# A change to a kernel

A Trainium2 kernel in raw Bass. Each change is traced through the code before it is run; then its result is given, and at the end why.

## The inputs

From the reference program:

~~~python
D_MODEL = 1024
BATCH = 1
SEQ = 512
DEPTH = 2
N_MIXERS = 2
N_LAYERS_A = (DEPTH + 1) // 2
N_LAYERS_B = DEPTH // 2
EPS = 1e-6
N_MOD = 6
MLA_HEADS = 16
Q_LORA = 512
KV_LORA = 256
QK_NOPE = 64
QK_ROPE = 32
V_HEAD = 64
ROPE_THETA = 10000.0
Q_BLOCK = 128
MASK_VALUE = -1e30
GDN_HEADS = 8
GDN_DK = 128
GDN_DV = 128
CONV_K = 4
CHUNK = 64
D_FF = 2816
N_EXPERTS = 8
TOP_K = 2
D_FF_EXPERT = 1408
MLA_IN = Q_LORA + KV_LORA + QK_ROPE
GDN_QKV = 2 * GDN_HEADS * GDN_DK + GDN_HEADS * GDN_DV
GDN_IN = GDN_QKV + GDN_HEADS * GDN_DV + 2 * GDN_HEADS
DEPTH_2 = 1
HEAD_DIM = 64
N_BRANCHES = 4
BRANCH_WIDTH = 256
RWKV_HEADS = 4
RWKV_WIDTH = RWKV_HEADS * HEAD_DIM
RWKV_DECAY_RANK = 64
RWKV_ICL_RANK = 64
RWKV_GATE_RANK = 128
RWKV_DECAY_SCALE = 0.606531
RWKV_LN_EPS = 64e-5
RWKV_COLS = 3 * RWKV_WIDTH + RWKV_DECAY_RANK + RWKV_ICL_RANK + RWKV_GATE_RANK
DIL_PATTERNS = ((128, 1), (512, 4), (2048, 16))
DIL_GROUPS = 3
DIL_HEADS_PER_GROUP = 4
DIL_QKV = DIL_HEADS * HEAD_DIM
def setup_inputs(seed=0):
    out = dict(first_inputs(seed))
    for name, value in second_inputs(seed + 1).items():
        if name != "x":
            out[name + "_2"] = value
    return out
def setup_inputs(seed=0):
    import zlib
    import numpy as np
    out = dict(_drawn_inputs(seed))
    spreads = {}
    factors = {'mla_q_norm': 6.69}
    for name, (base, spread) in spreads.items():
        noise = np.random.default_rng([zlib.crc32(name.encode()), seed]).standard_normal(out[name].shape)
        drawn = base * np.exp(spread * noise) if base else spread * noise
        out[name] = __import__('jax').numpy.asarray(drawn.astype(out[name].dtype))
    for name, factor in factors.items():
        out[name] = (out[name] * factor).astype(out[name].dtype)
    return out
~~~

## The kernel

This version passes the check below. Parts that the changes do not touch are left out, as marked.

~~~python
import math
from contextlib import ExitStack
import numpy as np
import concourse.bass as bass
from concourse import mybir
F32 = mybir.dt.float32
F32R = mybir.dt.float32r
I32 = mybir.dt.int32
ALU = mybir.AluOpType
ACT = mybir.ActivationFunctionType
AX = mybir.AxisListType.X
S = 512
P = 128
NEG = -1e30
FE = 1408
TILES = [-(-min(512, 1024 // (r + 1)) // 128) for r in range(8)]
BASE = [128 * sum(TILES[:r]) for r in range(8)]
ROWS = 128 * sum(TILES)
# ... lines 19 to 34 left out
    for _, k0, kc, m0, mw in pieces(K, M):
# ... lines 36 to 63 left out
    half = 16
# ... lines 65 to 186 left out
MUL, ADD, SUB, MAX, MIN = ALU.mult, ALU.add, ALU.subtract, ALU.max, ALU.min
GT, EQ = ALU.is_gt, ALU.is_equal
def stream():
# ... lines 190 to 193 left out
    def c(n):
        for _ in range(n):
            out.append(cond.pop(0))
# ... lines 197 to 211 left out
    turn = 0
# ... lines 213 to 245 left out
        self.h, self.name, self.core = nc.alloc_semaphore("s_" + name), name, core
        self.n, self.at, self.known, self.joined = 0, {}, known.get(name), 0
    def up(self, *events, by=1):
        self.n += by
        for e in events:
            self.at[(self.core.side, e) if self.core.side else e] = self.n
        return self.h, by
# ... lines 253 to 258 left out
        if not self.core.side and (1, event) in self.at:
# ... lines 260 to 268 left out
    def now(self):
        return self, self.n
class Seq:
    def __init__(self, eng):
        self.do, self.seen = eng, {}
    def wait_ge(self, *marks):
        for sem, value in marks:
            if value > self.seen.get(sem.name, 0):
                self.do.wait_ge(sem.h, value)
                self.seen[sem.name] = value
def tt(e, out, x, y, op):
    return e.do.tensor_tensor(out, x, y, op)
def ts(e, out, x, c0, c1, *ops):
    return e.do.tensor_scalar(out, x, c0, c1, *ops)
def stt(e, out, x, c, y, op0, op1):
    return e.do.scalar_tensor_tensor(out, x, c, y, op0, op1)
def act(e, out, x, f, **kw):
    return e.do.activation(out, x, f, **kw)
def free(use):
    return "free", use
# ... lines 289 to 291 left out
    def __init__(self, key, src, n, rs, gain, shift, dst, ring, src_ok, rs_ok, gain_ok=(), dst_ok=(), ring_ok=()):
        self.key, self.src, self.n, self.rs, self.gain, self.shift, self.dst, self.ring = key, src, n, rs, gain, shift, dst, ring
        self.src_ok, self.rs_ok, self.gain_ok, self.dst_ok, self.ring_ok = src_ok, rs_ok, gain_ok, dst_ok, ring_ok
class Core:
# ... lines 296 to 300 left out
        self.side = 0
        self.P, self.A, self.V, self.G = (self.sem(n) for n in ("matmuls", "scalar", "vector", "pool"))
        self.L = [self.sem(f"load{i}") for i in range(NST)]
# ... lines 304 to 307 left out
        self.place = {(n, i): k for k, (n, i, _) in enumerate(self.list)}
# ... lines 309 to 313 left out
        self.sent = 0
        self.expert = None
        self.use = {}
        self.prev = [None] * 8
        self.rot, self.turn = list(range(8)), 0
        self.memory()
    def sem(self, name):
        s = Sem(self.nc, name, self.known, self)
        self.sems.append(s)
        return s
    def at(self, name, shape, tile, dt=F32):
        return self.nc.alloc_sbuf_tensor_at(name, shape, dt, offset=BASE_SBUF + -(-int(tile * TILE) // 32) * 32)
    def memory(self):
        nc = self.nc
        self.ps = [nc.psum_tensor(f"ps{i}", [P, 512], F32).__enter__() for i in range(8)]
# ... lines 329 to 334 left out
        self.mod = [small[:, o + 48 * i:o + 48 * i + 48] for i in range(2)]
        self.col = small[:, o + 96:o + 160]
        self.cond = small[:, o + 160:o + 168]
        self.spare = small[:, o + 168:4096]
        self.heads = [(0, PRM[0][1]), (PRM[0][1], sum(w for _, w in PRM[0:3])), (n, n + sum(v.shape[1] for v in list(cst.values())[0:5]))]
        self.prm, o = {}, 0
# ... lines 341 to 354 left out
        self.sq = self.at("sq", [P, 512], 44)[:, :]
        part = self.at("part", [P, 2, 256], 45)
        self.part = [part[:, i, :] for i in range(2)]
    def c(self, n):
        return self.cst[n]
    def take(self, use, at=None):
        if at is None:
            at = self.rot[self.turn % len(self.rot)]
            self.turn += 1
        before, self.prev[at], self.use[self.side, use] = self.prev[at], use, at
        marks = [s(free(before)) for s in (self.A, self.V) if s.has(free(before))] if before else []
        assert marks or not before or self.A.known is None, (use, before)
        return self.ps[at], marks
    def bank(self, use):
        at = self.side, use
        return self.ps[self.use.get(at, self.known.get("use", {}).get(at, 0))]
    def banks(self, order):
        self.rot, self.turn = list(order), 0
    def size(self, i):
        name, n, _ = self.list[i]
        _, k0, kc, m0, mw = self.parts[name][n]
        return k0, kc, m0, mw
    def sync_load(self, upto):
        s = self.s
        while self.sent < min(upto, len(self.list)):
# ... lines 380 to 391 left out
            if name[:3] in ("gu1", "dn1"):
                src = self.d[name[:3]].rearrange("(e f) -> e f", e=8)[bass.DynSlice(self.expert[int(name[4:])], 1), off:off + P * w]
                src = src.rearrange("e (p n) -> (e p) n", p=P)
            else:
                src = self.d[name][off:off + P * w].rearrange("(p n) -> p n", p=P)
            s.do.dma_start(self.stage(i)[:, 0:w], src).then_inc(*self.load(i).up(i, by=16))
    def staging(self):
        self.slot, self.had, last, k, pool = [], [], {s: None for s in range(FIRST)}, FIRST, list(range(NST))
        self.opens, end = {}, None
        for i, (name, n, _) in enumerate(self.list):
# ... lines 402 to 419 left out
    def load(self, i):
        return (self.L + self.E + self.M)[self.slot[i]]
# ... lines 422 to 427 left out
        _, kc, _, mw = self.size(i)
# ... lines 429 to 432 left out
        _, kc, _, mw = self.size(i)
# ... lines 434 to 453 left out
        for j, half in list(self.due("a", name, n, more))[:halves]:
# ... lines 455 to 457 left out
        for j, half in list(self.due("v", name, n, more))[:halves]:
# ... lines 459 to 461 left out
        _, kc, _, mw = self.size(i)
# ... lines 463 to 465 left out
    def pe_gemm(self, key, name, ids, X, ok, at=(None, None), lead=1):
        p = self.p
        Xh, Xl = X
        KB = WSHAPE[name][0] // P
        got, ids = {}, list(ids)
        for first in [ids[0:lead]] + [[n] for n in ids[lead:]]:
            todo = []
            for n in first:
                i = self.place[name, n]
                k0, kc, m0, mw = self.size(i)
                if k0 == 0:
                    got.update({m0 + m: self.take((key, m0 + m), at[m]) for m in range(mw)})
                todo += [(n, i, m, kk) for m in range(mw) for kk in range(kc)]
            if first == ids[0:lead]:
                todo.sort(key=lambda o: (0, o[3]) if o[3] < 3 else (o[1], o[3]))
            for step, (n, i, m, kk) in enumerate(todo):
                k0, kc, m0, mw = self.size(i)
                hi, lo, wt = self.halved(i)
                q, (ps, vacant) = k0 + kk, got[m0 + m]
                wa, wb = hi[:, kk, m * P:(m + 1) * P], lo[:, kk, m * P:(m + 1) * P]
                if q == 0:
                    p.wait_ge(*vacant)
                p.wait_ge(wt(kk), *ok(q))
                self.mm(ps[:, :], wa, Xh[:, q, :], q == 0, False)
                self.mm(ps[:, :], wa, Xl[:, q, :], False, False)
                z = self.mm(ps[:, :], wb, Xh[:, q, :], False, q == KB - 1)
                if kk == kc - 1:
                    last = not any(o[0] == n for o in todo[step + 1:])
                    z.then_inc(*self.P.up(*([(key, m0 + m)] if q == KB - 1 else []), *([("w", i)] if last else [])))
                yield
# ... lines 496 to 512 left out
    def mm(self, out, lhsT, rhs, start=True, stop=True):
        return self.p.do.matmul(out, lhsT, rhs, start=start, stop=stop, skip_group_check=True)
# ... lines 515 to 517 left out
        v, V = self.v, self.V
# ... lines 519 to 531 left out
        use = ("mod", i, c)
        if (0, use) not in self.use:
# ... lines 534 to 539 left out
        ps = self.mod_bank(i, c)
# ... lines 541 to 548 left out
        ps = self.mod_bank(i, c)
# ... lines 550 to 555 left out
    def dve_mod(self, i, c, n=None):
        v, cols = self.v, slice(8 * c, 8 * c + 8)
        for o in range(4):
            v.wait_ge(self.P(("ada", i, 4 * c + o)))
        use = ("mod", i, c)
# ... lines 561 to 568 left out
    def gain(self, i, which):
        o = (i * 2 + (which > 0)) * 8
        return self.col[:, o:o + 8]
# ... lines 572 to 576 left out
        a, A = self.a, self.A
# ... lines 578 to 581 left out
        act(a, dst, dst, ACT.Exp, scale=-0.5, **kw).then_inc(*A.up(event))
    def pe_total(self, use, src, mark, ones=None, more=None):
        ps, vacant = self.take(use)
        ones = self.c("ones") if ones is None else ones
# ... lines 586 to 593 left out
    def dve_norm(self, N, after=None):
        v, V = self.v, self.V
# ... lines 596 to 613 left out
    def act_norm(self, N, after=None):
        a, A = self.a, self.A
# ... lines 616 to 640 left out
    def dve_add(self, key, m, src, g, mark, done=(), i=0, which=0):
        v, V = self.v, self.V
# ... lines 643 to 645 left out
        v, V = self.v, self.V
# ... lines 647 to 657 left out
class Mla:
    def mla(self):
        L = Space()
        L.X = tuple(self.at(n, [P, 8, 512], o, F32R) for n, o in (("xhi", 46), ("xlo", 54)))
        L.XK = tuple(t[:, 4:6, :] for t in L.X)
        L.V, L.O = self.at("mlav", [P, 4, 1024], 62), self.at("mlao", [P, 4, 1024], 70)
        L.raw = L.O[:, :, :].rearrange("p a b -> p (a b)").rearrange("p (m n) -> p m n", n=512)
        L.cs = self.at("rope", [P, 2, 512], 78)
        L.q = [self.at("mlaq", [96, 4, 512], 80)[:, i, :] for i in range(1)]
        q, k = self.at("mlaqh", [96, 4, 512], 80), self.at("mlakh", [96, 4, 512], 84)
        L.q, L.k = [q[:, i, :] for i in range(4)], [k[:, i, :] for i in range(4)]
        L.kr, L.tab = self.at("krope", [96, 512], 88)[:, :], self.at("tab", [P, 512], 89)[:, :]
        t, b, pt = self.at("tmp", [P, 4, 512], 90), self.at("prob", [P, 5, 512], 94), self.at("probt", [P, 4, 512], 99)
        L.tmp, L.sl, L.pt = [t[:, i, :] for i in range(4)], [b[:, i, :] for i in range(5)], [pt[:, i, :] for i in range(4)]
        L.rs, L.rq = L.sl[0], L.pt[0]
        L.XE = tuple(self.at(n, [P, 2, 512], o, F32R) for n, o in (("xkhi", 95), ("xklo", 97)))
        L.cols = [self.spare[:, 8 * i:8 * i + 8] for i in range(6)]
        L.scale = 96.0 ** -0.5
        L.raw_ok = lambda m: self.V(("win", "raw", m))
        L.n1 = Norm("n1", lambda m: self.x[:, m, :], 8, L.rs, self.gain(0, 0), self.mod[0][:, 0:8], L.X, L.tmp,
                    lambda m: [self.Dx("x")], [self.A("rs1")], [self.V(("n1", "gain"))],
                    (), [self.P(("sqx", 7))])
        L.nq = Norm("nq", lambda m: L.raw[:, m, :], 4, L.rq, self.prm["qn"], None, L.X, L.tmp,
                    lambda m: [L.raw_ok(m)], [self.A("rsq")], (), [self.P(("win", 6))], [self.V("krope"), self.P("sumq")])
        L.nk = Norm("nk", lambda m: L.raw[:, 4 + m, :], 2, L.rs, self.prm["kvn"], None, L.XE, [L.raw[:, 6, :], L.raw[:, 7, :]],
                    lambda m: [L.raw_ok(4 + m)], [self.A("rsk")])
# ... lines 684 to 694 left out
    def mla_pe(self, L):
        p, P_, A, V = self.p, self.P, self.A, self.V
        p.wait_ge(self.Dh[2]("constants head"))
        ps, vacant = self.take("sqx")
# ... lines 699 to 705 left out
        for step, _ in enumerate(self.pe_gemm("win", "win", (2, 0, 1, 3), L.X, self.normed("n1"))):
# ... lines 707 to 711 left out
        for _ in self.mla_project(L, 0):
# ... lines 713 to 722 left out
        def turn(n):
            w = (units[n][1] + 1) * P
            ps, vacant = self.take(("t", n))
            p.wait_ge(*vacant, A(("e", n)))
            for c in range(0, w, P):
                z = self.tr(ps[:, c:c + P], L.sl[n % 5][:, c:c + P])
            z.then_inc(*P_.up(("t", n)))
# ... lines 730 to 759 left out
        for _ in self.pe_gemm("wo", "wo", range(4), L.X, lambda q: [V(("ot", "l", q))]):
            pass
    def mla_act(self, L):
        a, A, P_, V = self.a, self.A, self.P, self.V
# ... lines 764 to 867 left out
        self.last_square = L.tmp[1], A(("wo", "q", 7))
    def rope_angles(self, L):
        v, V, A = self.v, self.V, self.A
# ... lines 871 to 1005 left out
class Ffn:
# ... lines 1007 to 1113 left out
    def ffn0_act(self, L):
# ... lines 1115 to 1120 left out
        def between(e, j):
# ... lines 1122 to 1124 left out
            elif 0 < n <= len(blank):
                a0 = blank[n - 1]
# ... lines 1127 to 1186 left out
    def ffn2_dve(self, L):
# ... lines 1188 to 1195 left out
        for m in range(8):
            y = L.acc[:, m, :]
            stt(v, y, y, self.prm["fpost"][:, m:m + 1], self.bank("f2sum")[:, :], MUL, MUL).then_inc(*V.up(("f2", "n", m)))
# ... lines 1199 to 1206 left out
class Gdn:
    LEVELS = (2, 4, 8, 16, 32, 64)
    def gdn(self):
# ... lines 1210 to 1239 left out
        self.banks(range(7))
        L.rounds = self.gdn_rounds()
        self.gdn_pe(L)
        self.gdn_act(L)
        self.gdn_dve(L)
# ... lines 1245 to 1251 stand in the diff
        self.gdn_out_pool(L)
        self.fence = [s.now() for s in (self.P, self.A, self.V, self.G)]
        self.x_ok = [self.V(("go", "x", 7))]
    def gdn_in_pe(self, L):
        p, P_, A = self.p, self.P, self.A
        self.pe_total("xs3", self.sq, self.V(("f0", "t", 6)), more=self.last_square)
        for _ in self.pe_gemm("gin", "gin", range(16), L.X, self.normed("n3"), lead=2):
            pass
# ... lines 1260 to 1269 left out
        self.mm(ps[:, 32:64], self.c("ones"), L.sm(1)).then_inc(*P_.up("gsum"))
    def gdn_in_act(self, L):
# ... lines 1272 to 1276 left out
        for n in range(16):
            self.act_ahead("gin", max(n, 1))
            for m in (2 * n, 2 * n + 1):
# ... lines 1280 to 1288 left out
                act(a, L.pad[m % 3][:, 4:516], self.bank(use)[:, :], ACT.Copy).then_inc(*A.up(free(use), ("padded", m)))
# ... lines 1290 to 1294 left out
        act(a, L.tmp[0][0:16, :], self.bank(("gba", 0))[0:16, :], ACT.Copy).then_inc(*A.up(free(("gba", 0)), "ba"))
        a.wait_ge(V("softplus"))
        act(a, L.sm(2), L.sm(2), ACT.Exp).then_inc(*A.up())
        a.wait_ge(A.now())
        act(a, L.sm(2), L.sm(2), ACT.Ln, bias=1.0).then_inc(*A.up("softplus"))
        act(a, L.sm(10)[:, 0:8], self.prm["alog"], ACT.Exp).then_inc(*A.up("alog"))
        act(a, L.s3(0), L.ba[:, :, 0:8], ACT.Exp, scale=-1.0).then_inc(*A.up("beta"))
        a.wait_ge(V("ksc"))
        act(a, L.sm(4), L.sm(4), ACT.Exp).then_inc(*A.up("ksc"))
        act(a, L.small[:, 5:7, :], L.small[:, 2:4, :], ACT.Exp).then_inc(*A.up("dec"))
# ... lines 1305 to 1369 left out
    def gdn_pe(self, L):
        p, P_, A, V, G = self.p, self.P, self.A, self.V, self.G
        done = self.gdn_ada(L)
        last = len(L.rounds) - 1
        tri, ident, ones = self.c("tri"), self.c("ident"), self.c("ones")
        p.wait_ge(*self.fence)
        for r, live in enumerate(L.rounds):
            for h, st in live:
# ... lines 1378 to 1380 left out
                S = [slice(c * P, (c + 1) * P) for c in range(4)]
# ... lines 1382 to 1446 left out
                elif st >= 17:
                    c, half = (0, 1) if st == 17 else ((st - 16) // 2, (st - 16) % 2)
# ... lines 1449 to 1475 left out
    def gdn_act(self, L):
# ... lines 1477 to 1481 left out
        for live in L.rounds:
            for h, st in live:
# ... lines 1484 to 1512 left out
                elif st >= 17:
                    c, half = (0, 1) if st == 17 else ((st - 16) // 2, (st - 16) % 2)
# ... lines 1515 to 1521 left out
    def gdn_dve(self, L):
# ... lines 1523 to 1530 left out
        for r, live in enumerate(L.rounds):
            for h, st in live:
# ... lines 1533 to 1535 left out
                idx = lambda c: slice(c * 8 + h, c * 8 + h + 1)
# ... lines 1537 to 1559 left out
                elif st >= 17:
                    c, half = (0, 1) if st == 17 else ((st - 16) // 2, (st - 16) % 2)
# ... lines 1562 to 1621 left out
    def gdn_out_pe(self, L):
        p, P_, V = self.p, self.P, self.V
        p.wait_ge(*self.fence)
        for h in range(8):
            ps, vacant = self.take(("go", "t", h))
            p.wait_ge((self.G if h % 3 == 2 else V)(("go", "o", h)), *vacant)
            for c in range(4):
# ... lines 1629 to 1636 stand in the diff
        act(a, L.sm(8), L.sm(8), ACT.Ln, bias=self.c("e6"), scale=1.0 / 128).then_inc(*A.up())
        a.wait_ge(A.now())
        act(a, L.sm(8), L.sm(8), ACT.Exp, scale=-0.5).then_inc(*A.up("go_rs"))
        for h in range(8):
            self.act_high("gy", L.X, h, L.tmp[h % 6], V(("gy", "r", h)))
        for n in range(4):
            self.act_ahead("go", n, n < 3)
# ... lines 1644 to 1646 left out
    def gdn_out_dve(self, L):
# ... lines 1648 to 1650 left out
        rsd = lambda h: L.sm(8)[:, h * 4:h * 4 + 4].unsqueeze(2).broadcast_to([P, 4, P])
        self.dve_gain("n4", 1, 3, "nf1")
        v.wait_ge(A("go_rs"))
        for h in range(8):
            O4 = c3(L.qkv[:, 16 + h, :])
            if h % 3 != 2:
                tt(v, O4, O4, rsd(h), MUL).then_inc(*V.up(("go", "o", h)))
            r, use = L.tmp[h % 6], ("go", "t", h)
# ... lines 1659 to 1666 stand in the diff
                    self.dve_sum("go", m - 1, L.tmp[0:2])
    def gdn_out_pool(self, L):
        g, G, A = self.g, self.G, self.A
        c3 = lambda ap: ap.rearrange("p (c i) -> p c i", c=4)
        g.wait_ge(*self.fence, A("go_rs"))
        for h in (2, 5):
            O4 = c3(L.qkv[:, 16 + h, :])
            rsd = L.sm(8)[:, h * 4:h * 4 + 4].unsqueeze(2).broadcast_to([P, 4, P])
            tt(g, O4, O4, rsd, MUL).then_inc(*G.up(("go", "o", h)))
class Moe:
    def moe(self):
        L = Space()
        L.X = tuple(self.at(n, [P, 8, 512], o, F32R) for n, o in (("mxhi", 46), ("mxlo", 54)))
        rows, t = self.at("mrows", [P, 4, 1024], 62), self.at("mtmp", [P, 8, 512], 70)
        L.rows, L.tmp = [rows[:, i, :] for i in range(4)], [t[:, i, :] for i in range(8)]
        L.H = tuple(self.at(n, [P, 11, 512], o, F32R) for n, o in (("mhhi", 78), ("mhlo", 89)))
        sm = self.at("msmall", [P, 516], 100)
        L.sm = sm[:, 0:384].rearrange("p (a n) -> p a n", a=12)
        L.s64, L.s8, L.came = sm[:, 384:448], sm[:, 448:496].rearrange("p (a n) -> p a n", a=6), sm[:, 496:516]
        L.f = lambda i: L.sm[:, i, :]
# ... lines 1687 to 1700 stand in the diff
        self.banks(range(4))
        self.route_pe(L)
        self.route_act(L)
        self.route_dve(L)
        self.route_pool(L)
        self.route_sync(L)
        self.banks(range(8))
# ... lines 1708 to 1712 left out
        self.combine_pe(L)
        self.combine_act(L)
        self.fence = [s.now() for s in (self.P, self.A, self.V, self.G)]
        self.x_ok = [self.V(("mo", "x", 7))]
# ... lines 1717 to 1766 stand in the diff
        v, V, P_, A = self.v, self.V, self.P, self.A
        f, s3, s8, s64 = L.f, L.s3, L.s8, L.s64
        m1, m2, m3 = L.m1, L.m2, L.m3
        v.wait_ge(*self.fence)
        v.do.tensor_copy(L.tok, self.c("tok")).then_inc(*V.up("tok"))
        gain = self.gain(1, 3)
# ... lines 1773 to 1806 stand in the diff
        run, key, rk = s8[:, 0, :], s8[:, 1, :], s8[:, 2, :]
        then(ts(v, run, tot(0), 1.0, None, MUL))
        for c in range(1, 4):
            then(tt(v, s64[:, 8 * c:8 * c + 8], s64[:, 8 * c:8 * c + 8], run, ADD))
            then(tt(v, run, run, tot(c), ADD))
        then(stt(v, key, run, 8.0, self.c("rank"), MUL, ADD))
# ... lines 1813 to 1816 left out
        then(v.do.tensor_reduce(rk, w64, AX, ADD))
        then(tt(v, w64, outer(rk), inner(self.c("io8")), EQ))
        then(tt(v, w64, w64, inner(self.c("base")), MUL))
        then(v.do.tensor_reduce(s8[:, 4, :], w64, AX, ADD))
        then(ts(v, s8[:, 4, :], s8[:, 4, :], 1.0, None, SUB))
        places = s64[:, 0:32].rearrange("p (c e) -> p c e", c=4)
        then(tt(v, places, places, s8[:, 4, :].unsqueeze(1).broadcast_to([P, 4, 8]), ADD))
# ... lines 1824 to 1860 stand in the diff
        for e in engines:
            e.wait_ge(self.V("flag"))
        flag = nc.values_load(L.flag[0:1, 0:1], min_val=0, max_val=1)
        before = [s.n for s in counts], self.sent, {k: set(x) for k, x in self.made.items()}, list(self.prev), self.turn
        loads = [s.n for s in self.L + self.M]
        seen = [dict(e.seen) for e in engines]
        self.side = 1
# ... lines 1868 to 1877 left out
        with nc.Else():
            self.experts_side(L, FEW)
            for e, s, value in zip(engines, counts, after):
                while s.n < value:
                    e.do.sem_inc(*s.up(by=min(value - s.n, 128)))
# ... lines 1883 to 1906 left out
        for e in (self.p, self.a, self.v, self.g):
            e.wait_ge(*all_done)
    def experts_pe(self, L, tiles):
        p, P_, A, V = self.p, self.P, self.A, self.V
# ... lines 1911 to 1917 stand in the diff
                    for m in range(q, q + 4):
                        k = self.tr(ps[:, (m - q) * P:(m - q + 1) * P], L.rows[i % 3][:, m * P:(m + 1) * P])
                    k.then_inc(*P_.up(("x", r, t, q)))
        def turn(r, j):
            n = tiles[r]
            ps, vacant = self.take(("h", r, j))
            p.wait_ge(*vacant)
            for t in range(n):
                if t % 2 == 0:
                    p.wait_ge(V(("z", r, j, t // 2)))
                k = self.tr(ps[:, t * P:(t + 1) * P], L.gate[L.z[r, j, t // 2] % 2][:, 256 + (t % 2) * P:384 + (t % 2) * P])
            k.then_inc(*P_.up(("h", r, j)))
# ... lines 1930 to 1968 left out
    def experts_act(self, L, tiles):
        a, A, P_, V = self.a, self.A, self.P, self.V
        def gather(r):
            for t in range(tiles[r]):
                for q in (0, 4):
                    use = ("x", r, t, q)
                    a.wait_ge(P_(use))
                    if r and q == 0 and t == 0:
                        a.wait_ge(P_(("w", self.place[f"gu1_{r - 1}", 10])))
                    act(a, L.X[0][:, q:q + 4, t * P:(t + 1) * P], self.bank(use)[:, :].rearrange("p (m n) -> p m n", m=4), ACT.Copy).then_inc(*A.up(("xh", r, t, q)))
        def turn(r, j):
            use = ("h", r, j)
            a.wait_ge(P_(use))
            if r and j == 0:
                a.wait_ge(P_(("w", self.place[f"dn1_{r - 1}", 7])))
            act(a, L.H[0][:, j, 0:tiles[r] * P], self.bank(use)[:, 0:tiles[r] * P], ACT.Copy).then_inc(*A.up(("hh", r, j)))
        gather(0)
        for r in range(8):
            n = tiles[r]
            for j in range(11):
                self.act_ahead(f"gu1_{r}", j)
                for i in range((n + 1) // 2):
# ... lines 1991 to 1994 left out
                    src = self.bank(use)[:, 0:256 * w].rearrange("p (t f) -> p t f", t=w)
                    act(a, L.gate[k % 2][:, 0:w * P].rearrange("p (t f) -> p t f", t=w), src[:, :, 0:P], ACT.Silu).then_inc(*A.up(("s", r, j, i)))
# ... lines 1997 to 2001 left out
            for m0 in range(4):
                for i in range(2):
                    self.act_ahead(f"dn1_{r}", 2 * m0 + i)
                for t in range(n):
# ... lines 2006 to 2010 left out
                    act(a, dst[:, 256 * (m0 % 2):256 * (m0 % 2) + 256], self.bank(use)[:, 0:256], ACT.Copy).then_inc(*A.up(free(use)))
                    if m0 % 2:
                        a0 = BASE[r] + t * P
                        a.wait_ge(A.now())
                        a.do.dma_start(self.d["yrows"][a0:a0 + P, 256 * (m0 - 1):256 * (m0 + 1)], dst).then_inc(*y.up(("y", r, m0 // 2, t), by=16))
    def experts_dve(self, L, tiles):
        v, V, P_, A = self.v, self.V, self.P, self.A
        def gather(r):
            for t in range(tiles[r]):
                for q in (0, 4):
# ... lines 2021 to 2023 left out
                    tt(v, l, self.bank(use)[:, :].rearrange("p (m n) -> p m n", m=4), h.bitcast(F32), SUB).then_inc(*V.up(("xl", r, t, q), free(use)))
        def turn(r, j):
            use, w = ("h", r, j), tiles[r] * P
            v.wait_ge(A(("hh", r, j)))
            tt(v, L.H[1][:, j, 0:w], self.bank(use)[:, 0:w], L.H[0][:, j, 0:w].bitcast(F32), SUB).then_inc(*V.up(("hl", r, j), free(use)))
        gather(0)
        for r in range(8):
            n = tiles[r]
            for j in range(11):
                self.dve_ahead(f"gu1_{r}", j)
                for i in range((n + 1) // 2):
                    w, k, use = min(2, n - 2 * i), L.z[r, j, i], ("gu", r, j, i)
                    src = self.bank(use)[:, 0:256 * w].rearrange("p (t f) -> p t f", t=w)
                    s, z = (L.gate[k % 2][:, c:c + w * P].rearrange("p (t f) -> p t f", t=w) for c in (0, 256))
                    v.wait_ge(A(("s", r, j, i)))
                    tt(v, z, s, src[:, :, P:256], MUL).then_inc(*V.up(("z", r, j, i), free(use)))
                if j:
                    turn(r, j - 1)
            if r < 7:
                gather(r + 1)
            turn(r, 10)
            for i in range(8):
# ... lines 2046 to 2066 stand in the diff
        g.wait_ge(self.P.now(), self.A.now(), self.V.now())
        for c in range(4):
            for n in range(2):
                at = bass.IndirectOffsetOnAxis(L.idx[:, 4 * n + c:4 * n + c + 1], 0)
                g.do.indirect_dma_start(L.sp[:, 2 * c + n, :], None, self.d["yrows"], at).then_inc(*self.Dg[2 * c + n].up("pair", by=16))
    def combine_dve(self, L):
        v, V = self.v, self.V
        v.wait_ge(V("shares"))
        for c in range(4):
            g1, g2 = L.sp[:, 2 * c, :], L.sp[:, 2 * c + 1, :]
            v.wait_ge(self.Dg[2 * c]("pair"))
            ts(v, g1, g1, L.e1[:, c:c + 1], None, MUL).then_inc(*V.up())
            v.wait_ge(self.Dg[2 * c + 1]("pair"), V.now())
            stt(v, g1, g2, L.e2[:, c:c + 1], g1, MUL, ADD).then_inc(*V.up(("sum", c)))
# ... lines 2081 to 2100 left out
    def pe_squares(self, use, ring):
        ps, vacant = self.take(use)
        self.p.wait_ge(*vacant)
        for m in range(8):
            self.p.wait_ge(self.A((use, "q", m)))
            self.mm(ps[:, :], self.c("ones"), ring[m % len(ring)], m == 0, m == 7).then_inc(*self.P.up((use, m), *([use] if m == 7 else [])))
# ... lines 2107 to 2121 left out
class Branches:
# ... lines 2123 to 2213 left out
    def units_pe(self, U, between=None):
# ... lines 2215 to 2221 left out
        def turn(n):
            W = U.width(n)
            p.wait_ge(A((U.key, "e", n)))
            for o in range(0, W, 512):
                w = min(512, W - o)
                ps, vacant = self.take((U.key, "t", n, o))
                p.wait_ge(*vacant)
                for c in range(0, w, P):
                    z = self.tr(ps[:, c:c + P], U.sl[n % len(U.sl)][:, o + c:o + c + P])
                z.then_inc(*P_.up((U.key, "t", n, o)))
# ... lines 2232 to 2354 left out
    def dilated_act(self, L, D):
        a, A, P_ = self.a, self.A, self.P
        a.wait_ge(*self.fence)
        def load(h):
            for g, tb in enumerate(D.tab[h % 2]):
                a.do.dma_start(tb, self.d["tab"][1 + 4 * g + h][:, 512 - tb.shape[1]:512]).then_inc(*self.Dd[h % 2][g].up(("tab", h, g), by=16))
# ... lines 2361 to 2643 left out
    def merge_act(self, L, M):
        a, A, V, G = self.a, self.A, self.V, self.G
        a.wait_ge(*self.fence)
        def load(m):
            i = (m - 1) % 4
            a.do.dma_start(M.g[i], L.gz[4 * m:4 * m + 4].rearrange("n p f -> p n f")).then_inc(*self.Dr[i].up(("gz", m), by=16))
# ... lines 2650 to 2712 left out
class Rwkv:
# ... lines 2714 to 2803 left out
    def rwkv_in_act(self, L, R):
# ... lines 2805 to 2824 left out
        for m in range(2):
# ... lines 2826 to 2840 left out
            for n in range(4):
                use = ("tm", m, n)
                a.wait_ge(P_(use))
                act(a, R.tm[:, n, :, m * P:(m + 1) * P], self.bank(use)[:, :].rearrange("p (i f) -> p i f", i=4), ACT.Copy,
                    scale=-1.0 if n == 1 else 1.0).then_inc(*A.up(free(use)))
# ... lines 2846 to 2900 left out
    def rwkv_solve_pe(self, L, R):
        p, P_, A, V, G = self.p, self.P, self.A, self.V, self.G
        S = [slice(i * P, (i + 1) * P) for i in range(4)]
# ... lines 2904 to 3199 left out
def program(nc, ins, items=None, stop=99):
    d = {n: nc.dram_tensor("in_" + n, v.shape, mybir.dt.from_np(v.dtype), kind="ExternalInput").ap() for n, v in ins.items()}
    d["hrows"] = nc.dram_tensor("hrows", (S, 1024), F32).ap()
# ... lines 3203 to 3218 left out
~~~

## The check

Each version is built for the chip and then run in the instruction-level simulator with its race detector on. The run must end, and the outputs must be finite and agree with the reference within bounds. A version can fail by a data race, a semaphore race, a deadlock, NaN or inf, wrong values, a read of memory that it has not written, or a refusal by the build. The simulator fills memory that was never written with NaN and refuses most reads of bytes that still belong to an earlier tile. The race detector takes semaphore waits and drains, with what follows from them, as order. Queue order serves between TensorE's matmuls and transposes, except in the row-tile case below; on another engine it does not order a compute instruction's write after an earlier compute instruction's read, whatever the distance. It also counts as data races, when nothing orders them, two engines on one PSUM bank and 32-partition quadrant, reads included; two matmuls from different row tiles of one tiling mode into one bank and quadrant; and two Pool instructions in which different Q7 cores both read or both write the same 16 partitions, the cores being counted from each operand's start partition. A wait on an engine's compute instruction covers its earlier compute instructions. Most reads of SBUF or PSUM bytes last written under another tensor's name are refused, padding included.

## Change 1, to the kernel above

~~~diff
--- before.py
+++ after.py
@@ -1245,7 +1245,9 @@
         self.gdn_pool(L)
         self.fence = [s.now() for s in (self.P, self.A, self.V, self.G)]
         L.X = tuple(self.at(n, [P, 8, 512], o, F32R) for n, o in (("gyhi", 46), ("gylo", 54)))
-        self.banks(range(8))
+        self.wrg, self.shifted, self.wrs = self.spare[:, 0:64], self.spare[:, 64:128], self.spare[:, 128:136]
+        self.count = self.at("count", [P, P], 101.25)[:, :]
+        self.banks(range(4))
         self.gdn_out_pe(L)
         self.gdn_out_act(L)
         self.gdn_out_dve(L)
@@ -1629,8 +1631,23 @@
                 s = slice(c * P, (c + 1) * P)
                 z = self.tr(ps[:, s], L.qkv[:, 16 + h, s])
             z.then_inc(*P_.up(("go", "t", h)))
-        for _ in self.pe_gemm("go", "go", range(4), L.X, lambda q: [V(("gy", "l", q))]):
-            pass
+        self.lb = [self.take(("lb", c), at=4 + c) for c in range(4)]
+        for k, _ in enumerate(self.pe_gemm("go", "go", range(4), L.X, lambda q: [V(("gy", "l", q))])):
+            if k == 32:
+                ps, vacant = self.take("count")
+                p.wait_ge(V("wrs"), *vacant)
+                self.mm(ps[:, 0:8], self.c("ones"), self.wrs)
+                self.mm(ps[:, P:2 * P], self.c("ones"), self.c("tri")).then_inc(*P_.up("count"))
+            elif k >= 48:
+                self.pe_scores((k - 48) // 4, k % 4)
+    def pe_scores(self, m, c):
+        p, (ps, vacant) = self.p, self.lb[c]
+        if m == 0:
+            p.wait_ge(*vacant)
+        p.wait_ge(self.V(("go", "x", m)))
+        z = self.mm(ps[:, 0:8], self.x[:, m, c * P:(c + 1) * P], self.wrg[:, 8 * m:8 * m + 8], m == 0, m == 7)
+        if m == 7:
+            z.then_inc(*self.P.up(("lb", c)))
     def gdn_out_act(self, L):
         a, A, V = self.a, self.A, self.V
         a.wait_ge(*self.fence)
@@ -1659,8 +1676,21 @@
             v.wait_ge(P_(use), *([V(("gy", "l", h - 6))] if h >= 6 else []))
             stt(v, r, self.bank(use)[:, :], self.prm["on"], L.sz[:, h, :], MUL, MUL).then_inc(*V.up(("gy", "r", h), free(use)))
             self.dve_low("gy", L.X, h, r, V.now())
+        by_block = lambda ap: ap.rearrange("p (m e) -> p m e", m=8)
+        col = lambda ap: ap.unsqueeze(2).broadcast_to([P, 8, 8])
         for n in range(4):
             self.dve_ahead("go", n, n < 3)
+            if n == 0:
+                v.wait_ge(V(("n4", "gain")), V(("mod", 1, 3)))
+                tt(v, by_block(self.wrg), by_block(self.prm["wr"]), col(self.gain(1, 3)), MUL).then_inc(*V.up("wrg"))
+                tt(v, by_block(self.shifted), by_block(self.prm["wr"]), col(self.mod[1][:, 24:32]), MUL).then_inc(*V.up())
+                v.wait_ge(V.now())
+                v.do.tensor_reduce(self.wrs, self.shifted.rearrange("p (m e) -> p e m", m=8), AX, ADD).then_inc(*V.up("wrs"))
+            elif n == 3:
+                b = self.bank("count")
+                v.wait_ge(P_("count"))
+                v.do.tensor_copy(self.shifted[:, 0:8], b[:, 0:8]).then_inc(*V.up("bias"))
+                v.do.tensor_copy(self.count, b[:, P:2 * P]).then_inc(*V.up("counted", free("count")))
             for m in (2 * n, 2 * n + 1):
                 self.dve_add("go", m, self.bank(("go", m))[:, :], self.mod[1][:, 16:24], P_(("go", m)), [free(("go", m))], 1, 2)
                 if m:
@@ -1687,14 +1717,17 @@
         L.s3 = lambda i: L.sm[:, i, :].rearrange("p (c e) -> p c e", c=4)
         L.m1, L.m2, L.m3 = L.sm[:, 8, 0:4], L.sm[:, 8, 4:8], L.sm[:, 8, 8:12]
         L.e1, L.e2 = L.sm[:, 9, 0:4], L.sm[:, 9, 4:8]
-        L.idx, L.ids, L.tok, L.ent, L.flag = (self.at(n, [P, w], 101.05 + o / 32, I32)[:, :] for n, w, o in (
-            ("idx", 8, 0), ("ids", 8, 1), ("tok", 4, 2), ("ent", 16, 3), ("flag", 1, 5)))
+        L.idx, L.ids, L.tok, L.ent, L.came0, L.flag = (self.at(n, [P, w], 101.05 + o / 32, I32)[:, :] for n, w, o in (
+            ("idx", 8, 0), ("ids", 8, 1), ("tok", 4, 2), ("ent", 16, 3), ("came0", 4, 4), ("flag", 1, 5)))
         L.rs, spare = self.at("mrs", [P, 512], 101.5)[:, :], self.at("mspare", [P, 512], 102.5)[:, :]
         L.gate = [L.tmp[6], L.tmp[7]]
         L.out = [self.sq, self.at("mout", [P, 512], 45)[:, :], L.rs, spare]
-        self.Dh = [self.sem(f"hrows{c}") for c in range(4)]
+        L.pick = [self.at(f"pick{n}", [P, 4, P], 78 + n)[:, :, :] for n in range(4)]
+        L.rows4, L.total, L.rst = rows, self.spare[:, 72:76], self.spare[:, 76:80]
+        self.Dh = [self.sem(f"hrows{c}") for c in range(2)]
+        self.Dahead = [self.sem(f"ahead{t}") for t in range(3)]
         self.Dsc = [self.sem(f"scatter{i}") for i in range(8)]
-        self.Dcame = [self.sem(f"came{i}") for i in range(2)]
+        self.Dcame = self.sem("came")
         self.Drow = {side: [self.sem(f"row{side}_{i}") for i in range(3)] for side in (1, 2)}
         self.Dy = {side: [self.sem(f"y{side}_{i}") for i in range(4)] for side in (1, 2)}
         self.Dg = [self.sem(f"gather{i}") for i in range(8)]
@@ -1717,50 +1750,64 @@
     def route_pe(self, L):
         p, P_, A, V = self.p, self.P, self.A, self.V
         p.wait_ge(*self.fence)
+        last, last_ok = self.last_square
+        blocks = [slice(c * P, (c + 1) * P) for c in range(4)]
+        for m in (4, 5):
+            for c in range(4):
+                self.pe_scores(m, c)
         self.pe_total("xs4", self.sq, V(("go", "t", 6)), more=self.last_square)
-        lb = [self.take(("lb", c), at=4 + c) for c in range(4)]
-        for m in range(8):
+        ps, vacant = self.take("total")
+        p.wait_ge(*vacant)
+        for c, s in enumerate(blocks):
+            self.mm(ps[:, c:c + 1], self.sq[:, s], self.c("ones")[:, 0:1], True, False)
+            z = self.mm(ps[:, c:c + 1], last[:, s], self.c("ones")[:, 0:1], False, True)
+        z.then_inc(*P_.up("total"))
+        for m in (6, 7):
+            for c in range(4):
+                self.pe_scores(m, c)
+        def turn(m):
             ps, vacant = self.take(("hr", m))
             p.wait_ge(A(("rn", m)), *vacant)
-            for c in range(4):
-                s = slice(c * P, (c + 1) * P)
-                if m == 0:
-                    p.wait_ge(*lb[c][1])
-                self.mm(lb[c][0][:, 0:8], L.tmp[m][:, s], self.prm["wr"][:, 8 * m:8 * m + 8], m == 0, m == 7)
+            for s in blocks:
                 z = self.tr(ps[:, s], L.tmp[m][:, s])
-            z.then_inc(*P_.up(("hr", m), *([("lb", c) for c in range(4)] if m == 7 else [])))
+            z.then_inc(*P_.up(("hr", m)))
+        for m in range(6):
+            turn(m)
         ps, vacant = self.take("ranks")
         p.wait_ge(V("taken"), *vacant)
         self.mm(ps[:, 0:32], self.c("tri"), L.f(6))
         self.mm(ps[:, 32:64], self.c("ones"), L.f(6)).then_inc(*P_.up("ranks"))
+        for m in (6, 7):
+            turn(m)
+        for n in range(4):
+            ps, vacant = self.take(("came", n), at=4 + n)
+            p.wait_ge(V(("pick", n)), *vacant)
+            for c in range(4):
+                z = self.mm(ps[:, 0:1], L.pick[n][:, c, :], self.c("tok")[:, c:c + 1], c == 0, c == 3)
+            z.then_inc(*P_.up(("came", n)))
     def route_act(self, L):
-        a, A, P_, V, G = self.a, self.A, self.P, self.V, self.G
+        a, A, P_, V = self.a, self.A, self.P, self.V
         a.wait_ge(*self.fence)
         self.pin("natural_log_exp_and_others")
         self.act_rstd("xs4", 1024, "e6", L.rs, "rs4")
+        a.wait_ge(P_("total"))
+        act(a, L.rst, self.bank("total")[:, 0:4], ACT.Ln, bias=self.c("e6"), scale=1.0 / 1024).then_inc(*A.up(free("total")))
+        a.wait_ge(A.now())
+        act(a, L.rst, L.rst, ACT.Exp, scale=-0.5).then_inc(*A.up("rst"))
         def norm(m):
             r = L.tmp[m]
             a.wait_ge(V(("rn", m)))
             act(a, r, r, ACT.Identity, bias=self.mod[1][:, 24 + m:25 + m]).then_inc(*A.up(("rn", m)))
-        for m in range(3):
-            norm(m)
+        norm(0)
+        norm(1)
         for m in range(8):
-            if m + 3 < 8:
-                norm(m + 3)
+            if m + 2 < 8:
+                norm(m + 2)
             a.wait_ge(P_(("hr", m)))
-            for c in range(2):
-                act(a, L.rows[c][:, m * P:(m + 1) * P], self.bank(("hr", m))[:, c * P:(c + 1) * P], ACT.Copy).then_inc(
-                    *A.up(*([("hrow", m), free(("hr", m))] if c else [])))
-        for c in range(4):
-            a.wait_ge((A if c < 2 else V)(("hrow", 7)))
-            a.do.dma_start(self.d["hrows"][c * P:(c + 1) * P, :], L.rows[c]).then_inc(*self.Dh[c].up("hrows", by=16))
+            src = self.bank(("hr", m))[:, :].rearrange("p (c n) -> p c n", c=4)
+            act(a, L.rows4[:, :, m * P:(m + 1) * P], src, ACT.Copy).then_inc(*A.up(("hrow", m), free(("hr", m))))
         a.wait_ge(V("gap"))
         act(a, L.e2, L.m3, ACT.Exp).then_inc(*A.up("e2"))
-        for i in range(8):
-            a.wait_ge(self.Dsc[i]("sent"))
-        table = self.d["place"].rearrange("(p t) c -> p (t c)", p=P)
-        for i, (a0, a1) in enumerate(((0, TILES[0]), (TILES[0], ROWS // P))):
-            a.do.dma_start(L.came[:, a0:a1], table[:, a0:a1]).then_inc(*self.Dcame[i].up("came", by=16))
         self.pin("silu_and_others")
         a.wait_ge(*self.blank)
     def route_dve(self, L):
@@ -1773,34 +1820,31 @@
         v.wait_ge(A("rs4"), V(("n4", "gain")))
         def norm(m):
             stt(v, L.tmp[m], self.x[:, m, :], gain[:, m:m + 1], L.rs, MUL, MUL).then_inc(*V.up(("rn", m)))
-        for m in range(3):
-            norm(m)
-        for m in range(8):
-            if m + 3 < 8:
-                norm(m + 3)
-            v.wait_ge(A(("hrow", m)))
-            for c in range(2, 4):
-                v.do.tensor_copy(L.rows[c][:, m * P:(m + 1) * P], self.bank(("hr", m))[:, c * P:(c + 1) * P]).then_inc(
-                    *V.up(*([("hrow", m), free(("hr", m))] if c == 3 else [])))
+        norm(0)
+        norm(1)
         def then(z, *events):
             z.then_inc(*V.up(*events))
             v.wait_ge(V.now())
         wide = lambda ap: ap.unsqueeze(2).broadcast_to([P, 4, 8])
         rank = self.c("rank").unsqueeze(1).broadcast_to([P, 4, 8])
-        v.wait_ge(P_(("lb", 3)))
+        v.wait_ge(P_(("lb", 3)), A("rst"), V("bias"))
         for c in range(4):
-            then(v.do.tensor_copy(f(0)[:, 8 * c:8 * c + 8], self.bank(("lb", c))[:, 0:8]), free(("lb", c)))
-        def first(src, mx, cand, pick):
+            then(stt(v, f(0)[:, 8 * c:8 * c + 8], self.bank(("lb", c))[:, 0:8], L.rst[:, c:c + 1], self.shifted[:, 0:8], MUL, ADD), free(("lb", c)))
+        def first(src, mx, cand, pick, ms):
             then(v.do.tensor_reduce(mx, s3(src), AX, MAX))
             then(tt(v, s3(cand), s3(src), wide(mx), EQ))
+            norm(ms[0])
             then(tt(v, s3(cand), s3(cand), rank, MUL))
             then(v.do.tensor_reduce(m3, s3(cand), AX, MAX))
+            norm(ms[1])
             then(tt(v, s3(pick), s3(cand), wide(m3), EQ))
             then(stt(v, s3(pick), s3(cand), 0.0, s3(pick), GT, MUL))
-        first(0, m1, 1, 2)
+        first(0, m1, 1, 2, (2, 3))
         then(stt(v, f(3), f(2), -3e38, f(0), MUL, ADD))
-        first(3, m2, 4, 5)
+        first(3, m2, 4, 5, (4, 5))
         then(tt(v, f(6), f(2), f(5), ADD), "taken")
+        norm(6)
+        norm(7)
         v.wait_ge(P_("ranks"))
         then(v.do.tensor_copy(s64, self.bank("ranks")[:, 0:64]), free("ranks"))
         tot = lambda c: s64[:, 32 + 8 * c:40 + 8 * c]
@@ -1824,37 +1868,71 @@
         for n, pick in enumerate((2, 5)):
             then(tt(v, s3(7), places, s3(pick), MUL))
             then(v.do.tensor_reduce(s8[:, 5, 4 * n:4 * n + 4], s3(7), AX, ADD))
-        then(v.do.tensor_copy(L.idx, s8[:, 5, :]), "idx")
-        then(ts(v, L.ent[:, 0:8], L.idx, 127, None, ALU.bitwise_and))
-        then(ts(v, L.ent[:, 8:16], L.idx, 7, None, ALU.logical_shift_right))
-        then(stt(v, L.ent[:, 0:8], L.ent[:, 0:8], ROWS // P, L.ent[:, 8:16], MUL, ADD), "entries")
+        near = s64[:, 32:36]
+        then(tt(v, near, s8[:, 5, 0:4], s8[:, 5, 4:8], MIN))
+        then(ts(v, near, near, 1.0, None, ADD))
+        def pick(n):
+            then(tt(v, L.pick[n], self.count.unsqueeze(1).broadcast_to([P, 4, P]), near.unsqueeze(2).broadcast_to([P, 4, P]), EQ), ("pick", n))
+            if n < 3:
+                then(ts(v, near, near, 128.0, None, SUB))
+        def came(n):
+            v.wait_ge(P_(("came", n)))
+            v.do.tensor_copy(L.came0[:, n:n + 1], self.bank(("came", n))[:, 0:1]).then_inc(*V.up(("came", n), free(("came", n))))
+        pick(0)
+        pick(1)
         then(tt(v, w64, inner(rk), outer(self.c("io8")), EQ))
         then(tt(v, w64, w64, inner(self.c("io8")), MUL))
         then(v.do.tensor_reduce(s8[:, 3, :], w64, AX, ADD))
         then(v.do.tensor_copy(L.ids, s8[:, 3, :]), "ids")
+        came(0)
+        pick(2)
+        came(1)
+        pick(3)
+        came(2)
         then(tt(v, w64, outer(rk), inner(self.c("io8")), EQ))
         then(tt(v, w64, w64, inner(self.c("lim")), MUL))
         then(v.do.tensor_reduce(key, w64, AX, ADD))
         then(tt(v, key, run, key, GT))
         then(v.do.tensor_reduce(m3[:, 0:1], key, AX, MAX))
+        came(3)
         then(v.do.tensor_copy(L.flag, m3[:, 0:1]), "flag")
+        then(v.do.tensor_copy(L.idx, s8[:, 5, :]), "idx")
+        then(ts(v, L.ent[:, 0:8], L.idx, 127, None, ALU.bitwise_and))
+        then(ts(v, L.ent[:, 8:16], L.idx, 7, None, ALU.logical_shift_right))
+        then(stt(v, L.ent[:, 0:8], L.ent[:, 0:8], ROWS // P, L.ent[:, 8:16], MUL, ADD), "entries")
         then(tt(v, m3, m2, m1, SUB), "gap")
         v.wait_ge(A("e2"))
         then(ts(v, L.e1, L.e2, 1.0, None, ADD))
         then(v.do.reciprocal(L.e1, L.e1))
         then(tt(v, L.e2, L.e2, L.e1, MUL), "shares")
     def route_pool(self, L):
-        g, G, V = self.g, self.G, self.V
+        g, V = self.g, self.V
         g.wait_ge(*self.fence)
+        g.wait_ge(*[self.Dh[c]("hrows") for c in range(2)])
+        for t in range(3):
+            g.wait_ge(V(("came", t)))
+            at = bass.IndirectOffsetOnAxis(L.came0[:, t:t + 1], 0)
+            g.do.indirect_dma_start(L.rows[t], None, self.d["hrows"], at).then_inc(*self.Dahead[t].up("row", by=16))
         g.wait_ge(V("tok"), V("entries"), self.Dz[0]("vacant"))
         for c in range(4):
             for n in range(2):
                 at = bass.IndirectOffsetOnAxis(L.ent[:, 4 * n + c:4 * n + c + 1], 0)
                 g.do.indirect_dma_start(self.d["place"], at, L.tok[:, c:c + 1].bitcast(F32), None).then_inc(*self.Dsc[2 * c + n].up("sent", by=16))
+        for i in range(8):
+            g.wait_ge(self.Dsc[i]("sent"))
+        table = self.d["place"].rearrange("(p t) c -> p (t c)", p=P)
+        g.do.dma_start(L.came[:, TILES[0]:], table[:, TILES[0]:]).then_inc(*self.Dcame.up("came", by=16))
     def route_sync(self, L):
-        self.s.wait_ge(self.V("ids"))
-        self.expert = [self.nc.values_load(L.ids[0:1, r:r + 1], engines=[mybir.EngineType.SP], min_val=0, max_val=7) for r in range(8)]
+        s = self.s
+        for half in range(2):
+            cols = slice(512 * half, 512 * half + 512)
+            s.wait_ge(self.A(("hrow", 4 * half + 3)))
+            s.do.dma_start(self.d["hrows"].rearrange("(c p) f -> p c f", p=P)[:, :, cols], L.rows4[:, :, cols]).then_inc(*self.Dh[half].up("hrows", by=16))
+        s.wait_ge(self.V("ids"))
+        load = lambda r: self.nc.values_load(L.ids[0:1, r:r + 1], engines=[mybir.EngineType.SP], min_val=0, max_val=7)
+        self.expert = [load(0)]
         self.sync_load(self.place["gu1_0", 0] + NST)
+        self.expert += [load(r) for r in range(1, 8)]
     def experts(self, L):
         nc, engines = self.nc, (self.p, self.a, self.v, self.g, self.s)
         counts = (self.P, self.A, self.V, self.G)
@@ -1911,7 +1989,7 @@
         def gather(r):
             for t in range(tiles[r]):
                 i = L.slot[r, t]
-                p.wait_ge(self.Drow[self.side][i % 3](("row", r, t)))
+                p.wait_ge(self.Dahead[t]("row") if i < 3 else self.Drow[self.side][i % 3](("row", r, t)))
                 for q in (0, 4):
                     ps, vacant = self.take(("x", r, t, q))
                     p.wait_ge(*vacant)
@@ -2046,21 +2124,21 @@
                 self.dve_ahead(f"dn1_{r}", i)
     def experts_pool(self, L, tiles):
         g = self.g
-        for c in range(4):
-            g.wait_ge(self.Dh[c]("hrows"))
         for r in range(8):
-            g.wait_ge(self.Dcame[min(r, 1)]("came"))
             for t in range(tiles[r]):
                 i, n = L.slot[r, t], BASE[r] // P + t
-                if i >= 3:
-                    before = L.skeys[i - 3]
-                    g.wait_ge(self.P(("x", *before, 4)))
-                at = bass.IndirectOffsetOnAxis(L.came[:, n:n + 1].bitcast(I32), 0)
+                if i < 3:
+                    continue
+                if r:
+                    g.wait_ge(self.Dcame("came"))
+                g.wait_ge(self.P(("x", *L.skeys[i - 3], 4)))
+                rows = L.came0[:, t:t + 1] if r == 0 else L.came[:, n:n + 1].bitcast(I32)
+                at = bass.IndirectOffsetOnAxis(rows, 0)
                 g.do.indirect_dma_start(L.rows[i % 3], None, self.d["hrows"], at).then_inc(*self.Drow[self.side][i % 3].up(("row", r, t), by=16))
         for y in self.Dy[self.side]:
             g.wait_ge(y.now())
     def experts_sync(self, L):
-        self.s.wait_ge(self.Dh[3]("hrows"))
+        self.s.wait_ge(*[self.Dh[c]("hrows") for c in range(2)])
         self.sync_load(self.place["rw", 0] + NST)
     def combine_pool(self, L):
         g = self.g
~~~

### Trace

1. Hunks in order.
 - gdn: views `wrg`, `shifted`, `wrs` of `spare`; new `count` at tile 101.25; rotation cut from 8 banks to 4.
 - gdn_out_pe: banks 4..7 taken as `lb`, a `count` bank, router scores woven into the `go` gemm.
 - gdn_out_dve: folded router weights, bias, `count`.
 - moe: `came0`, `pick` at 78..81, `rows4`, `rst`; `Dh` 4→2, `Dahead` +3, `Dcame` 2→1, so the semaphore total is unchanged.
 - route_pe/act/dve: `total`, four-block row copies, `came` matmuls, reordered norms.
 - route_pool: three early gathers and the table load. route_sync: the `hrows` stores and split id loads.
 - experts_pe/pool/sync: slots 0..2 use `Dahead`.

2. Is the `go` step count right? `for n in range(4)` with `m in (2 * n, 2 * n + 1)` gives two columns per piece. With 8 K-blocks that is 16 steps per piece, 64 in all. k=32 is the first step of piece 2. k=48..63 gives scores m=0..3 for c=0..3; route_pe adds 4,5 and 6,7. Each bank gets m=0..7 once, with start only at 0 and stop at 7.

3. Banks. The eight `("go","t",h)` takes use 0..3 twice. Then (go,0..3) take 0..3 and (go,4),(go,5) take 0,1. `count` takes 2, (go,6) takes 3 and (go,7) takes 0. Can PE block at k=32? It waits for `V("wrs")`, made at DVE n=0, and for free (go,2), made at DVE n=1. That needs P(go,2), issued at k=23. No cycle. (go,7) needs free (go,4), after P(go,4) at k=39. DVE n=3 waits for `P_("count")`, which was issued at k=32. With four banks, transpose h=4 needs free of h=0, which DVE gives before it needs anything of h=4.

4. `count` starts two groups in one bank, at columns 0:8 and 128:256. The second start clears bits, not data, as the Trainium skill's PSUM page says. Neither accumulates, so both stand. DVE overwrites `shifted[:, 0:8]` after the reduce read it: is that ordered? `v.wait_ge(P_("count"))` follows PE's wait for `V("wrs")`, the reduce's own increment. Closed.

5. Who guards `wrg` for PE? `p.wait_ge(self.V(("go", "x", m)))`; the adds come after the `wrg` increment on DVE, and a wait covers earlier instructions. The algebra holds: x·(wr·gain) times the token's rstd plus Σ shift·wr is the old logit.

6. Address sums. `ent` rounds to 207168 and ends at 207232. `came0` starts at 207232 and ends at 207248. `flag` is at 207296. `count` spans 207360 to 207872, where `mrs` (101.5) begins. `msmall` ends at 206848+2064=208912−... that sum is wrong: `msmall` begins at 100·2048=204800 and ends at 206864, below `idx` at 206976. No overlap among these tensors of Moe. Which Gdn tensor lies at 101.25 is left out.

7. `rst` is `spare` 76:80, inside the old `shifted` but past the 8 bias columns at 64:72. ACT writes it after the fence, so after the reduce. `wrg` at 0:64 is untouched.

8. `total`: columns 0..3, each with start then accumulate, finished before the next start. The groups never interleave, so cleared bits harm nothing. It reads `last` after xs4, while DVE's first norms wait only for `A("rs4")`. Could `norm(0)` overwrite `last`? Only if Gdn's square buffer lies in tiles 70..77; its layout is left out, so nothing printed shows an overlap.

9. Moe rotation: xs4 0, total 1, hr0 2, hr1 3, hr2 0, hr3 1, hr4 2, hr5 3, ranks 0, hr6 1, hr7 2. Frees: xs4 through act_rstd (left out), total through `free("total")`, `count` through V, hr through ACT. Deadlock? hr0..5 need norms 0..5, which DVE issues before `"taken"` with no wait for hr. ACT at m=4 needs norm 6, issued right after taken. ranks needs taken and free hr2. hr6 and hr7 follow. DVE then waits for ranks, issued before hr6. It runs through.

10. `came` takes banks 4..7; the earlier users `lb` are freed by DVE before the picks. `near` is s64 32:36, whose totals were last read when `run` was set from `tot(0)`, ahead of the run loop; `places` uses 0:32. Values: subtracting 1 after the base makes `tri` inclusive, so `count[j]`=j+1 and `near`=idx+1. n=0 matches idx 0..127; n=3 matches 384..511. Rank 0 has the lowest base and four tiles, so the minimum picks its entry; other tokens give at least 513 and match nothing. An empty slot gives token 0, a legal row.

11. `near` is decremented after `then` waited for the pick, and PE reads `pick` under `V(("pick", n))`. H later reuses 78..; ACT's H writes wait for P marks later than the came matmuls.

12. hrows: `s.wait_ge(self.A(("hrow", 4 * half + 3)))` covers columns m=0..3, then 4..7. ACT copies all four blocks, so no DVE mark is lost. Pool waits for both `Dh` before gathering into `L.rows[t]`, so neither the stores' SBUF reads nor the DRAM rows race. The Trainium skill's DMA page wants exactly such a completion wait.

13. Does an id load come too late? Items from gu1_0 need `expert[0]` for 11+8 pieces; NST is left out, but it would have to exceed 19. V("ids") needs nothing from SP's later work.

14. Table: TILES = 4,4,3,2,2,2,2,1, sum 20. `L.came[:, 4:]` loads after all eight `sent`, on the same queue with waits, and is read for r≥1 after `Dcame`. Rank 0 reads `came0`: for (0,3) Pool has waited for `V(("came", t))` only to t=2, but also for `V("entries")`, which is later than came(3). Closed.

15. Slots 0..2: `self.Dahead[t]("row") if i < 3` equals the right buffer only when i=t with r=0. TILES[0]=4 satisfies this. `FEW` is in left-out lines; FEW[0] below 3 would put rank 1 in a prefetched slot and give wrong values. Not shown. Slot 3 on waits `P(("x", *skeys[i - 3], 4))` before overwriting, and PE's read of slots 0..2 was behind `Dahead`.

16. The event `"idx"` moved behind `"flag"`. The printed combine gather waits for `self.V.now()`, which covers the copy. Removed ACT waits for `sent` moved to Pool with the table load. `"flag"` now precedes `"entries"`, yet DVE issues both before entering experts, and Pool waits for entries itself.

17. Forecast. No printed line fails. The riskiest new access is the early gather into `L.rows[t]` over `rows4`, closed by `g.wait_ge(*[self.Dh[c]("hrows") for c in range(2)])`. Remaining doubt sits in unseen `FEW`, the Gdn memory at 101.25, and the place of `last`. A pass is expected.

Verdict before the run: it passes the check (chance of passing: 70 in 100).

### Result

The version passed the check. It also gave the right result on a Trainium2 chip.

## Why change 1 passed

A near version failed with a data race:

~~~text
PsumBankConflict: PSUM bank conflict (core 0): DVE READ(ps3) and the earlier PE WRITE(ps3) both use PSUM bank 3, partitions 0-31, and nothing orders them: the earlier instruction is PE instruction #4894 and engine DVE is only synchronized with PE instructions through #4890.
Prior Instruction I-10854 :  PE Matmult out=[dt.float32@ps3_set+1:[[512, 128], [1, 1]]] in=[dt.float32@small_49_set+3777:[[4096, 128], [1, 1]], dt.float32@pick1_10769_set+384:[[512, 128], [1, 128]]] start_tensor_calc=False stop_tensor_calc=True tile_size=(128, 128) tile_position=(0, 0)  update:S[s_matmuls]++1
[cut]
~~~

From that version to this one:

~~~diff
--- before.py
+++ after.py
@@ -1780,10 +1780,9 @@
         for m in (6, 7):
             turn(m)
-        ps, vacant = self.take("came")
-        p.wait_ge(*vacant)
         for n in range(4):
-            p.wait_ge(V(("pick", n)))
+            ps, vacant = self.take(("came", n), at=4 + n)
+            p.wait_ge(V(("pick", n)), *vacant)
             for c in range(4):
-                z = self.mm(ps[:, n:n + 1], L.pick[n][:, c, :], self.c("tok")[:, c:c + 1], c == 0, c == 3)
+                z = self.mm(ps[:, 0:1], L.pick[n][:, c, :], self.c("tok")[:, c:c + 1], c == 0, c == 3)
             z.then_inc(*P_.up(("came", n)))
     def route_act(self, L):
@@ -1879,5 +1878,5 @@
         def came(n):
             v.wait_ge(P_(("came", n)))
-            v.do.tensor_copy(L.came0[:, n:n + 1], self.bank("came")[:, n:n + 1]).then_inc(*V.up(("came", n), *([free("came")] if n == 3 else [])))
+            v.do.tensor_copy(L.came0[:, n:n + 1], self.bank(("came", n))[:, 0:1]).then_inc(*V.up(("came", n), free(("came", n))))
         pick(0)
         pick(1)
~~~

The riskiest place is the four `came` groups. DVE runs `pick(0)`, `pick(1)`, then `came(0)`. By then the signal `("pick", 1)` is already given, so PE may issue group 1 while DVE copies group 0's result. `came(0)` waits only for `P_(("came", 0))`.

`ps, vacant = self.take(("came", n), at=4 + n)` keeps this right: group n writes only bank 4+n and DVE reads only that bank, so the overlap touches two banks. Entry is guarded by `*vacant`, the `lb` frees that DVE gives before the picks.

The near version took one bank, `self.take("came")`, and separated the groups by column `n:n + 1`. Its message shows that overlap: a DVE read of ps3 against PE instruction #4894, which writes column 1 from `pick1` at +384, so group 1, c=3. DVE was synchronized only through #4890, four matmuls earlier, likely group 0's last.

The deciding rule is stated by the message and by the Trainium skill's PSUM page: two engines on one bank and quadrant must be ordered, and disjoint columns do not help. That page has such pairs raising an error on trn2. The passing version also gave the right result on the chip; no chip run of the near version is shown.

The trace in hindsight. The forecast was right. Step 10 comes nearest: it puts `came` in banks 4..7 and closes their earlier `lb` users. It never asks whether group n+1's matmul can run during DVE's copy of group n, which is what the four banks are for. Its closing step instead ranks the early gather as riskiest.



Steps 6, 8 and 13 left doubts on unprinted lines: the Gdn tensor at 101.25, the place of `last`, and NST. The passing run settles these for the simulator. Step 15's `FEW` stays open, since nothing printed says which branch the run took.

To carry over. When PE fills several small results that another engine drains one at a time, check whether the next group can start before the previous copy ends. If it can, separate columns of one PSUM bank are not enough unless the reader waits for the last group before its first copy; separate banks or a wait on the copy also serve.
